# A change to a kernel

A Trainium2 kernel in raw Bass for eight cores. Each change is traced through the code before it is run; then its result is given, and at the end why.

## The inputs

From the reference program:

~~~python
D_MODEL = 2048
BATCH = 1
SEQ = 256
DEPTH = 1
HEAD_DIM = 128
MIX_WIDTH = D_MODEL
DIFF_WIDTH = MIX_WIDTH // 4
DIL_WIDTH = MIX_WIDTH - DIFF_WIDTH
N_DIL_HEADS = DIL_WIDTH // HEAD_DIM
DIL_CONFIGS = ((128, 1), (512, 4), (2048, 16))
DIL_BLOCK = 64
DIFF_QK_DIM = 64
DIFF_V_DIM = 2 * DIFF_QK_DIM
N_DIFF_HEADS = DIFF_WIDTH // DIFF_V_DIM
DIFF_QK_WIDTH = N_DIFF_HEADS * 2 * DIFF_QK_DIM
IN_WIDTH = 3 * DIL_WIDTH + 2 * DIFF_QK_WIDTH + DIFF_WIDTH
Q_BLOCK = 128
ROPE_THETA = 500000.0
ROPE_FRACTION = 4
PEER_HEADS = 8
PEER_N_KEYS = 128
PEER_N_EXPERTS = PEER_N_KEYS * PEER_N_KEYS
PEER_KEY_DIM = 256
PEER_TOPK = 16
PEER_TOKEN_BLOCK = 64
LN_EPS = 1e-5
NEG_BIG = -1e30
DEEPNORM_ALPHA = (2.0 * DEPTH) ** 0.25
DEEPNORM_BETA = (8.0 * DEPTH) ** -0.25
kernel_name = "hybrid_dilated_diffattn_peer_encoder_layer"
_drawn_inputs = setup_inputs
def setup_inputs(seed: int = 0) -> dict:
    key = jax.random.key(seed)
    ks = jax.random.split(key, 20)
    f32 = jnp.float32
    def nrm(k, shape, scale):
        return jax.random.normal(k, shape, f32) * scale
    col_scale = jnp.concatenate([
        jnp.ones((2 * DIL_WIDTH,), f32), jnp.full((DIL_WIDTH,), DEEPNORM_BETA, f32),
        jnp.ones((2 * DIFF_QK_WIDTH,), f32), jnp.full((DIFF_WIDTH,), DEEPNORM_BETA, f32)])
    return {
        "x": nrm(ks[0], (BATCH, SEQ, D_MODEL), 1.0),
        "ln_emb_g": 1.0 + nrm(ks[1], (D_MODEL,), 0.02),
        "ln_emb_b": nrm(ks[2], (D_MODEL,), 0.02),
        "w_in": nrm(ks[3], (DEPTH, D_MODEL, IN_WIDTH), D_MODEL ** -0.5) * col_scale,
        "dil_norm_g": 1.0 + nrm(ks[4], (DEPTH, HEAD_DIM), 0.02),
        "lambda_q1": nrm(ks[5], (DEPTH, DIFF_QK_DIM), 0.1),
        "lambda_k1": nrm(ks[6], (DEPTH, DIFF_QK_DIM), 0.1),
        "lambda_q2": nrm(ks[7], (DEPTH, DIFF_QK_DIM), 0.1),
        "lambda_k2": nrm(ks[8], (DEPTH, DIFF_QK_DIM), 0.1),
        "subln_g": 1.0 + nrm(ks[9], (DEPTH, DIFF_V_DIM), 0.02),
        "w_out": nrm(ks[10], (DEPTH, MIX_WIDTH, D_MODEL), MIX_WIDTH ** -0.5 * DEEPNORM_BETA),
        "ln1_g": 1.0 + nrm(ks[11], (DEPTH, D_MODEL), 0.02),
        "ln1_b": nrm(ks[12], (DEPTH, D_MODEL), 0.02),
        "peer_w_query": nrm(ks[13], (DEPTH, D_MODEL, PEER_HEADS * PEER_KEY_DIM), D_MODEL ** -0.5),
        "peer_sub_keys": nrm(ks[14], (DEPTH, PEER_HEADS, 2, PEER_N_KEYS, PEER_KEY_DIM // 2), (PEER_KEY_DIM // 2) ** -0.5),
        "peer_u": nrm(ks[15], (DEPTH, PEER_N_EXPERTS, D_MODEL), D_MODEL ** -0.5),
        "peer_v": nrm(ks[16], (DEPTH, PEER_N_EXPERTS, D_MODEL), DEEPNORM_BETA),
        "ln2_g": 1.0 + nrm(ks[17], (DEPTH, D_MODEL), 0.02),
        "ln2_b": nrm(ks[18], (DEPTH, D_MODEL), 0.02),
    }
def setup_inputs(seed=0):
    import zlib
    import numpy as np
    out = dict(_drawn_inputs(seed))
    spreads = {}
    factors = {'lambda_q1': 8.0, 'subln_g': 3.18, 'ln2_g': 2.822, 'ln2_b': 2.841}
    for name, (base, spread) in spreads.items():
        noise = np.random.default_rng([zlib.crc32(name.encode()), seed]).standard_normal(out[name].shape)
        drawn = base * np.exp(spread * noise) if base else spread * noise
        out[name] = __import__('jax').numpy.asarray(drawn.astype(out[name].dtype))
    for name, factor in factors.items():
        out[name] = (out[name] * factor).astype(out[name].dtype)
    return out
~~~

## The kernel

This version passes the check below. Parts that the changes do not touch are left out, as marked.

~~~python
import math
import numpy as np
import concourse.bass as bass
from concourse import mybir
from concourse.alu_op_type import AluOpType as ALU
F32 = mybir.dt.float32
U32 = mybir.dt.uint32
I32 = mybir.dt.int32
ACT = mybir.ActivationFunctionType
AX_X = mybir.AxisListType.X
CORES = 8
P = 128
D = 2048
S = 256
OWN = S // CORES
T = S // P
KT = D // P
N = P // OWN
W = D // N
PER = W // P
DH = 128
DIL_HEADS = 12
DIFF_HEADS = 4
HEADS = DIL_HEADS + DIFF_HEADS
GROUPS = HEADS // N
DIFF_DQ = 64
ROPE_THETA = 500000.0
HALF_DIL = DH // 4 // 2
HALF_DIFF = DIFF_DQ // 4 // 2
ROPE_W = 2 * HALF_DIL + 2 * HALF_DIFF
ROT = 2 * HALF_DIL
REST = DH - ROT
MAP_ROT, MAP_REST = ROT // 2, REST // 2
HEADS_ROT = PER * ROT
DIL_CONFIGS = ((128, 1), (512, 4), (2048, 16))
PEER_HEADS = 8
N_KEYS = 128
TOPK = 16
UNITS = PEER_HEADS // N
PICKS = UNITS * TOPK
LN_EPS = 1e-5
ALPHA = 2.0 ** 0.25
LAM_INIT = 0.8 - 0.6 * math.exp(-0.0)
LOWEST = -3.0e38
HALVES = 2
HALF_W = W // HALVES
HALF_D = D // HALVES
assert MAP_ROT == 2 * HALF_DIFF and HEADS_ROT == P and DIFF_HEADS == N and GROUPS == PER
TILES = KT
ROT_TILES = D * HEADS * ROT // (P * D)
QUERY_TILES = TILES // GROUPS
KTS = KT // QUERY_TILES
BLOCK = 32
BLOCKS = REST // BLOCK
KEY_TILES = N * BLOCKS * BLOCK // P
BATCHES = GROUPS + 1
Q0 = ROT_TILES
FRONT = ROT_TILES + QUERY_TILES
GROUP = QUERY_TILES + KEY_TILES
V0 = Q0 + GROUPS * GROUP
O0, E0 = V0 + TILES, V0 + 2 * TILES
Z_AHEAD = 3
SLOTS = 16
LEAD = 8
BUNCH = 4
C_ROPE = 0
C_ROPEQ = C_ROPE + T * ROPE_W
C_IOTA = C_ROPEQ + ROPE_W
C_CHUNK = C_IOTA + TOPK
C_GAIN = C_CHUNK + N
C_BIAS = C_GAIN + KT
C_END = C_BIAS + KT
def row_group(n, block):
    return block + (block >= n)
def rot_tile(i):
    return 2 * i
def tile_of(n, r):
    return n - (n > r)
def core_order(core):
    return (np.arange(S) + OWN * core) % S
def shape_mask(core):
    pos = core_order(core)
    q, k = pos[:OWN, None], pos[None, :]
    count = np.zeros((OWN, S), np.int64)
    for window, dilation in DIL_CONFIGS:
        near = np.abs(q // dilation - k // dilation) <= window // (2 * dilation)
        count += near & (q % dilation == k % dilation)
    return np.where(count > 0, np.log(np.maximum(count, 1)), -1e30).astype(np.float32)
def shape_constants(core):
    c = np.zeros((P, C_GAIN), np.float32)
    part = np.arange(P)
    pos = core_order(core)
# ... lines 93 to 100 left out
    c[:, C_ROPEQ:C_IOTA] = np.tile(rope[:OWN], (N, 1))
# ... lines 102 to 105 left out
    def __init__(self, eng, sem):
        self.eng, self.sem, self.n = eng, sem, 0
    def step(self, ins):
        ins.then_inc(self.sem, 1)
        self.n += 1
        return self.n
    def done(self, ins):
        self.eng.wait_ge(self.sem, self.step(ins))
def encoder_layer(nc, x, constants, log_counts, w_k_rot, w_k, w_q, w_v, w_out, w_query, head_rows, ln_gains,
                  keys_t, peer_u, peer_v, out):
    KB = 1024
    at = [16512]
    def take(name, shape, dt=F32):
        size = 4 * int(np.prod(shape[1:]))
        t = nc.alloc_sbuf_tensor_at(name, shape, dt, offset=at[0])
        at[0] += size + -size % 32
        return t
    def over(name, shape, offset, dt=F32):
        return nc.alloc_sbuf_tensor_at(name, shape, dt, offset=offset)
    cst = take("cst", [P, C_END])
    made = take("made", [P, 3, P])
    mask = take("mask", [P, S])
# ... lines 128 to 141 left out
    emb_shift = take("emb_shift", [P, 1])
    diff_bias = take("diff_bias", [P, KT])
    den = take("den", [P, BATCHES])
    rden = take("rden", [P, BATCHES])
# ... lines 146 to 149 left out
    HT = at[0]
    hT = take("hT", [P, KT, S])
    QW = at[0]
    qw = take("qw", [P, D])
    qwT_even = take("qwT_even", [P, KT, P])
    STAGE = at[0]
    qwT_odd = take("qwT_odd", [P, KT, P])
    SMALL = at[0]
    kT = take("kT", [P, GROUPS, S])
    probs = take("probs", [P, BATCHES, S])
    OWN_ROWS = at[0]
    h1T = take("h1T", [P, PER, P])
    at[0] += -at[0] % 64
    RING = at[0]
# ... lines 164 to 184 left out
    k_rope_tmp = over("k_rope_tmp", [P, 2, 2, T * DIL_HEADS * HALF_DIL], QW)
    zT = over("zT", [P, KT, PER * P], HT)
    gain_rows = over("gain_rows", [P, W], STAGE + 4 * KB)
    gains = over("gains", [P, 4, W], QW + 8 * KB)
    PICK, KEYS = HT - 16 * KB, HT - 8 * KB
# ... lines 190 to 218 left out
    FREE_SLOTS = (QW + 8 * KB - HT) // (4 * D)
    ROW_SLOTS = FREE_SLOTS + SLOTS
    ALL_TILES = E0 + TILES
    LAST_TILES = ALL_TILES - SLOTS
    rows = [over(f"rows{i}", [P, D], HT + i * 4 * D if i < FREE_SLOTS else
                 RING + (LAST_TILES + i - FREE_SLOTS) % SLOTS * 4 * D) for i in range(ROW_SLOTS)]
    bank = [nc.alloc_psum_tensor(f"bank{b}", [P, W], F32) for b in range(8)]
    ident, same, chunkT = (made[:, i, :] for i in range(3))
    sem = nc.alloc_semaphore
    x_in = [[sem(f"x_in{t}_{i}") for i in range(2)] for t in range(T)]
    const_in, mask_in, head_row_in, gain_rows_in, keys_in = (sem(n) for n in (
        "const_in", "mask_in", "head_row_in", "gain_rows_in", "keys_in"))
    placed, shaped, const_spread, const_out = (sem(n) for n in ("placed", "shaped", "const_spread", "const_out"))
    w_in = [sem(f"w_in{s}") for s in range(SLOTS)]
    w_used = sem("w_used")
    fills, map_zeros = sem("fills"), sem("map_zeros")
    emb_var, emb_root, emb_shifted = sem("emb_var"), sem("emb_root"), sem("emb_shifted")
    first_normed, second_normed, own_ready, diff_bias_done = (sem(n) for n in (
        "first_normed", "second_normed", "own_ready", "diff_bias_done"))
    h_turned, h_copied, k_used = sem("h_turned"), sem("h_copied"), sem("k_used")
    k_out_act, k_out_dve, k_roped, k_turned, k_copied = (sem("k_" + n) for n in (
        "out_act", "out_dve", "roped", "turned", "copied"))
    lam_sums, lam_exps = sem("lam_sums"), sem("lam_exps")
    q_out_act, q_out_dve, q_roped, q_rest_turned, q_rest_copied, q_rot_turned, q_rot_copied = (sem("q_" + n) for n in (
        "out_act", "out_dve", "roped", "rest_turned", "rest_copied", "rot_turned", "rot_copied"))
    qw_stepped, qw_done, qw_act, qw_dve = (sem("qw_" + n) for n in ("stepped", "done", "out_act", "out_dve"))
    qw_turned, qwT_act, qwT_dve = sem("qw_turned"), sem("qwT_copied_act"), sem("qwT_copied_dve")
    scored, maxed, exped, weighed, p_turned = (sem("att_" + n) for n in (
        "scored", "maxed", "exped", "weighed", "turned"))
    pT_act, pT_dve = sem("att_copied_act"), sem("att_copied_dve")
    z_done, z_act, z_dve = sem("z_done"), sem("z_copied_act"), sem("z_copied_dve")
    o_done = sem("o_done")
    o_squares, o_eps, o_root, o_normed, o_turned, o_copied = (sem("o_" + n) for n in (
        "squares", "eps", "root", "normed", "turned", "copied"))
    gain_spread, gain_out = sem("gain_spread"), sem("gain_out")
    residual = sem("residual")
    wide_st, wide_sum, wide_var, wide_root = (sem("wide_" + n) for n in ("stats", "sums", "var", "root"))
    h1_done, h1_turned, h1_copied = sem("h1_done"), sem("h1_turned"), sem("h1_copied")
    e_out, e_turned, e_copied, ks_done, ks_out = (sem("query_" + n) for n in (
        "out", "turned", "copied", "scored", "scores_out"))
    x_spread, x_out = sem("x_spread"), sem("x_out")
    pick_shift, pick_exp, pick_ready = sem("pick_shift"), sem("pick_exp"), sem("pick_ready")
    row_in = [sem(f"row_in{s}") for s in range(ROW_SLOTS)]
    dotted, gelued, coef_ready, row_used = sem("dotted"), sem("gelued"), sem("coef_ready"), sem("row_used")
    half_ready, half_in = sem("half_ready"), [sem(f"half_in{i}") for i in range(HALVES)]
    eps_filled, last_mean = sem("eps_filled"), sem("last_mean")
    final_done, stored = sem("final_done"), sem("stored")
    def load(eng, tile):
        if tile < FRONT:
            i, j = divmod(tile, 2)
            source = w_k_rot[i] if j == 0 else w_q[i]
        elif tile < V0:
            g, j = divmod(tile - Q0, GROUP)
            source = w_q[g * QUERY_TILES + j] if j < QUERY_TILES else w_k[g * KEY_TILES + j - QUERY_TILES]
        else:
            source = next(array[tile - first] for array, first in (
                (w_query, E0), (w_out, O0), (w_v, V0)) if tile >= first)
        return eng.dma_start(slot(tile)[:], source).then_inc(w_in[tile % SLOTS], 16)
    def slot(tile):
        return ring[tile % SLOTS]
    def wait_tile(eng, tile):
        eng.wait_ge(w_in[tile % SLOTS], 16 * (tile // SLOTS + 1))
    def wait_used(eng, tile):
        i, j = divmod(tile, 2)
        if tile < FRONT and j == 0:
            eng.wait_ge(k_used, (i + 1) * (KT // ROT_TILES))
        elif tile < FRONT:
            eng.wait_ge(w_used, i + 1)
        else:
            eng.wait_ge(w_used, tile - ROT_TILES + 1)
    def rot_weights(kt):
        i, part = divmod(kt, KT // ROT_TILES)
        return ring[rot_tile(i)][:, part * HEADS * ROT:(part + 1) * HEADS * ROT]
    def u_at(k):
        return k if k < LEAD else 2 * k - LEAD
    def v_at(k):
        return LEAD + 1 + 2 * k if k < PICKS - LEAD else PICKS + k
    def pick_at(g):
        if g < LEAD:
            return True, g
        if g < 2 * PICKS - LEAD:
            return g % 2 == 0, (g + LEAD) // 2 if g % 2 == 0 else (g - LEAD) // 2
        return False, g - PICKS
    def wait_row(eng, g):
        eng.wait_ge(row_in[g % ROW_SLOTS], 16 * (g // ROW_SLOTS + 1))
    WARM_BANK = 5
    H_BANKS = (6, 7)
    K_BANKS, KT_BANKS = (2, 3), (4, 7)
    CONST_BANKS = K_BANKS
    Q_BANKS = (1, 7)
    QW_BANKS = (0, 1, 2, 3)
    TURN_BANKS = (5, 6)
    SCORE_BANK = 4
    P_BANKS = (0, 1)
    def turn_bank(j):
        return bank[H_BANKS[j % 2]][:]
    def query_tile(g, kt):
        return rot_tile(kt // KTS) + 1 if g == 0 else Q0 + g * GROUP + kt // KTS
    def group_of(b):
        return max(b - 1, 0)
    def key_tile(b, t):
        return Q0 + group_of(b) * GROUP + QUERY_TILES + t
    def wait_weighted(eng, b):
        if b == 0:
            eng.wait_ge(qw_done, 1)
        else:
            wait_used(eng, key_tile(b, KEY_TILES - 1))
    def blocks_of(b):
        return {0: (0, 1), 1: (1, 2)}.get(b, (0, 1, 2))
    def maps_of(g):
        return 2 if g == 0 else 1
    def batches_of(g):
        return slice(0, 2) if g == 0 else slice(g + 1, g + 2)
    def query_bank(g):
        return bank[Q_BANKS[0 if g == 0 else 1]]
    def queries_seen(g):
        return 4 + 3 * g
    def rest_turn_bank(g):
        return bank[TURN_BANKS[0]][:, 0:2 * P] if g == 0 else bank[Q_BANKS[1]][:, P:2 * P]
    def rot_turn_bank(g):
        return bank[TURN_BANKS[1]][:, 0:2 * P] if g == 0 else bank[Q_BANKS[1]][:, 2 * P:3 * P]
    def score_bank(b):
        return bank[Q_BANKS[1] if b == BATCHES - 1 else SCORE_BANK][:, 0:S]
    def qwT(b):
        return qwT_odd if b % 2 else qwT_even
    def wide_turn_bank(b, c):
        return bank[TURN_BANKS[(b * N + c) % 2]][:]
    def qwT_part(b, c):
        return (qwT(b)[:, c * PER:(c + 1) * PER, :],
                wide_turn_bank(b, c).rearrange("p (k q) -> p k q", k=PER))
    def wait_qwT(eng, b, c):
        eng.wait_ge(qwT_dve if c % 2 else qwT_act, b * N // 2 + c // 2 + 1)
    ALL, FIRST, LAST = slice(0, GROUPS * P), slice(0, (GROUPS - 1) * P), slice((GROUPS - 1) * P, GROUPS * P)
    def z_bank(d):
        return bank[(2, 3, 5, 4)[d % 4]]
    O_BANKS = (0, 1, 6, 7)
    X_BANKS = (0, 2, 4, 6)
    QUERY_BANK, QUERY_T_BANK, KEY_S_BANK = (3, 4), (5, 6), (7, 1)
    V_BANKS, FILL_BANK = (2, 4), 6
    FILLED_ROWS, FILLERS = 5, 2
    DIL_SCALE, DIFF_SCALE = DH ** -0.5, DIFF_DQ ** -0.5
    def token_rows(n):
        return slice(n * OWN, (n + 1) * OWN)
    with nc.Block() as block:
# ... lines 363 to 379 left out
        def _(pool):
# ... lines 381 to 394 left out
            for g in range(2 * PICKS):
# ... lines 396 to 403 left out
                if g == 2 * PICKS - 1:
                    pool.wait_ge(half_ready, 1)
                    v_halves = peer_v.rearrange("e (h c) -> (e h) c", h=HALVES)
                    for i in range(HALVES):
                        nc.gpsimd.indirect_dma_start(
                            rows[g % ROW_SLOTS][:, i * HALF_D:(i + 1) * HALF_D], None, v_halves,
                            bass.IndirectOffsetOnAxis(half_row[:, i:i + 1], 0)).then_inc(half_in[i], 16)
                    continue
                nc.gpsimd.indirect_dma_start(
                    rows[g % ROW_SLOTS][:], None, peer_u if of_u else peer_v,
                    bass.IndirectOffsetOnAxis(pick_row[:, k:k + 1], 0)).then_inc(row_in[g % ROW_SLOTS], 16)
        @block.scalar
        def _(act):
            act.dma_start(own_mask[:], log_counts).then_inc(mask_in, 16)
            act.dma_start(head_row[:], head_rows).then_inc(head_row_in, 16)
            act.wait_ge(x_in[0][0], 16)
            act.dma_start(cst[:], constants).then_inc(const_in, 16)
            act.wait_ge(emb_shifted, 1)
            for q in range(N):
# ... lines 423 to 429 left out
            nc.scalar.copy(lamv[:], bank[CONST_BANKS[1]][:, 2 * DH:4 * DH].rearrange("p (v d) -> p v d", v=4)
                           ).then_inc(const_out, 1)
            def with_gain(to, turned, d, bias):
                return nc.scalar.activation(to, turned, ACT.Identity, bias=bias,
                                            scale=cst[:, C_GAIN + d:C_GAIN + d + 1])
            act.wait_ge(const_in, 16)
            for j in range(KT // 2):
                act.wait_ge(h_turned, j + 1)
                for kt in (2 * j, 2 * j + 1):
                    with_gain(hT[:, kt, :], turn_bank(j)[:, kt % 2 * S:(kt % 2 + 1) * S], kt,
                              cst[:, C_BIAS + kt:C_BIAS + kt + 1]).then_inc(h_copied, 1)
            act.wait_ge(h_copied, KT)
            nc.scalar.activation(own[:], hT[:, :, 0:OWN], ACT.Copy, scale=ALPHA).then_inc(own_ready, 1)
            def queries_out(g):
                wait_used(act, query_tile(g, KT - 1))
                r, queries_of = slice(0, P // 2), query_bank(g)
                if g == 0:
                    for to, first, last in ((q_rest[r, 0, 0:80], 0, 80), (q_rest[r, 1, 80:DH], 80, DH)):
                        nc.scalar.activation(to, queries_of[r, first:last], ACT.Copy, scale=DIFF_SCALE).then_inc(q_out_act, 1)
                else:
                    nc.scalar.activation(q_rest[r, 0, :], queries_of[r, 0:DH], ACT.Copy, scale=DIL_SCALE
                                         ).then_inc(q_out_act, 1)
                for n in (0, 1):
                    nc.scalar.copy(q_turned[token_rows(n), :], queries_of[token_rows(n), n * ROT:(n + 1) * ROT]
                                   ).then_inc(q_out_act, 1)
            def queries_copied(g):
                act.wait_ge(q_rest_turned, g + 1)
                nc.scalar.copy(qT_rest[:, batches_of(g), :], rest_turn_bank(g).rearrange("p (b q) -> p b q", q=P)
                               ).then_inc(q_rest_copied, 1)
            def rotated_queries_copied(g):
                act.wait_ge(q_rot_turned, g + 1)
                nc.scalar.copy(qT_rot[:, batches_of(g), :], rot_turn_bank(g).rearrange("p (b q) -> p b q", q=P)
                               ).then_inc(q_rot_copied, 1)
            def qw_out(b):
                wait_weighted(act, b)
                act.wait_ge(qw_turned, b * N)
                for c in range(0, N, 2):
                    nc.scalar.copy(qw[:, c * W:(c + 1) * W], bank[QW_BANKS[c]][:]).then_inc(qw_act, 1)
            def qwT_out(b):
                for c in range(0, N, 2):
                    act.wait_ge(qw_turned, b * N + c + 1)
                    to, turned = qwT_part(b, c)
                    nc.scalar.copy(to, turned).then_inc(qwT_act, 1)
            def exponentials(b):
                act.wait_ge(maxed, b + 1)
                nc.scalar.activation(probs[:, b, :], probs[:, b, :], ACT.Exp, bias=neg_max[:, b:b + 1], scale=-1.0,
                                     accum_out=den[:, b:b + 1]).then_inc(exped, 1)
# ... lines 477 to 492 left out
            qw_out(2)
            rotated_queries_copied(1)
            qwT_out(2)
            queries_out(2)
            queries_copied(2)
            exponentials(1)
            qw_out(3)
            rotated_queries_copied(2)
            qwT_out(3)
            queries_out(3)
            queries_copied(3)
            exponentials(2)
            qw_out(4)
            rotated_queries_copied(3)
            qwT_out(4)
            exponentials(3)
            def probs_out(part, columns):
                act.wait_ge(p_turned, part + 1)
                nc.scalar.copy(probsT[:, 0, columns], bank[P_BANKS[0]][:, columns]).then_inc(pT_act, 1)
            probs_out(0, FIRST)
            exponentials(BATCHES - 1)
            for j in range(4):
                act.dma_start(gain_rows[j * OWN:j * OWN + N, :], ln_gains[:, j]).then_inc(gain_rows_in, 16)
            probs_out(1, LAST)
            for d in range(0, KT, 2):
                act.wait_ge(z_done, d + 1)
                if d == 0:
                    act.wait_ge(diff_bias_done, 1)
                with_gain(zT[:, d, P:], z_bank(d)[:, P:], d, cst[:, C_BIAS + d:C_BIAS + d + 1]).then_inc(z_act, 1)
                with_gain(zT[:, d, 0:P], z_bank(d)[:, 0:P], d, diff_bias[:, d:d + 1]).then_inc(z_act, 1)
            for i, b in enumerate(O_BANKS):
                act.wait_ge(o_done, i + 1)
                nc.scalar.activation(square[:, i, :], bank[b][:, 0:DH], ACT.Square, accum_out=sumsq[:, i:i + 1]
                                     ).then_inc(o_squares, 1)
            act.wait_ge(o_turned, 1)
            nc.scalar.copy(mixT[:], bank[0][:].rearrange("p (i q) -> p i q", i=PER)).then_inc(o_copied, 1)
            for j in range(4):
                act.wait_ge(gain_spread, j + 1)
                if j == 2:
                    nc.scalar.activation(gains[:, j, :], bank[2 + j][:], ACT.Copy, scale=-0.5).then_inc(gain_out, 1)
                else:
                    nc.scalar.copy(gains[:, j, :], bank[2 + j][:]).then_inc(gain_out, 1)
            act.wait_ge(h1_turned, 1)
            nc.scalar.copy(h1T[:], bank[2][:].rearrange("p (i q) -> p i q", i=PER)).then_inc(h1_copied, 1)
            for u in range(UNITS):
                wait_used(act, E0 + (u + 1) * KT // UNITS - 1)
                nc.scalar.copy(query[:, 2 * u:2 * u + 2, :], bank[QUERY_BANK[u]][:, 0:2 * P].rearrange(
                    "p (c e) -> p c e", c=2)).then_inc(e_out, 1)
                act.wait_ge(e_turned, u + 1)
                nc.scalar.copy(queryT[:, 2 * u:2 * u + 2, :], bank[QUERY_T_BANK[u]][:, 0:2 * P].rearrange(
                    "p (c q) -> p c q", c=2)).then_inc(e_copied, 1)
                act.wait_ge(ks_done, u + 1)
                nc.scalar.copy(key_s[:, u, :, :], bank[KEY_S_BANK[u]][:, 0:2 * N_KEYS].rearrange(
# ... lines 546 to 566 left out
        def _(dve):
# ... lines 568 to 574 left out
            def half_stats(t, i):
                dve.wait_ge(x_in[t][i], 16)
                for q in (2 * i, 2 * i + 1):
                    n = step_of(nc.vector.bn_stats(emb_stats[:, t, q, :], h[:, t, q * 512:(q + 1) * 512]))
                return n
            def variance(t, n):
                dve.wait_ge(chain.sem, n)
                done(nc.vector.bn_aggr(meanvar[:, t, :], emb_stats[:, t, :, :]))
                nc.vector.tensor_scalar(rstd[:, t, 0:1], meanvar[:, t, 1:2], LN_EPS, None, ALU.add).then_inc(emb_var, 1)
            half_stats(0, 0)
            variance(0, half_stats(0, 1))
# ... lines 586 to 595 left out
            def rotation(x1, x2, cos, sin, tmp1, tmp2, last=None):
                def sines():
                    step_of(nc.vector.tensor_tensor(tmp1, x1, sin, ALU.mult))
                    done(nc.vector.tensor_tensor(tmp2, x2, sin, ALU.mult))
                def cosines():
                    step_of(nc.vector.tensor_tensor(x1, x1, cos, ALU.mult))
                    done(nc.vector.tensor_tensor(x2, x2, cos, ALU.mult))
                def sums():
                    step_of(nc.vector.tensor_tensor(x1, x1, tmp2, ALU.subtract))
                    ins = nc.vector.tensor_tensor(x2, x2, tmp1, ALU.add)
                    if last is None:
                        step_of(ins)
                    else:
                        ins.then_inc(last, 1)
                return [sines, cosines, sums]
            def key_rotation(first, heads, width, half, tab, tmp):
                v = k_rows[:, :, first:first + heads * width].rearrange("p t (a w) -> p t a w", w=width)
                tabs = cst[:, C_ROPE:C_ROPEQ].rearrange("p (t w) -> p t w", t=T)
                shape = [P, T, heads, half]
                cos, sin = (tabs[:, :, tab + c * half:tab + (c + 1) * half].unsqueeze(2).broadcast_to(shape)
                            for c in range(2))
                tmps = [tmp[:, c, 0:T * heads * half].rearrange("p (t a w) -> p t a w", t=T, a=heads)
                        for c in range(2)]
                return rotation(v[:, :, :, 0:half], v[:, :, :, half:2 * half], cos, sin, *tmps, k_roped)
# ... lines 620 to 632 left out
            def query_rotation(g):
# ... lines 634 to 636 left out
                shape = [P, maps, half]
                cos, sin = (cst[:, C_ROPEQ + tab + k * half:C_ROPEQ + tab + (k + 1) * half].unsqueeze(1)
                            .broadcast_to(shape) for k in range(2))
                tmp = [q_rope_tmp[:, k, :].rearrange("p (a w) -> p a w", a=maps) for k in range(2)]
# ... lines 641 to 645 left out
                for m in range(maps):
                    part = slice(m * width, (m + 1) * width)
                    shape = [P, N, width]
                    nc.vector.scalar_tensor_tensor(
                        q_rot[:, m, :, part], q_turned[:, part].unsqueeze(1).broadcast_to(shape),
                        DIFF_SCALE if g == 0 else DIL_SCALE,
                        cst[:, C_CHUNK:C_CHUNK + N].unsqueeze(2).broadcast_to(shape), ALU.mult, ALU.mult
                        ).then_inc(q_roped, 1)
            def qw_out(b):
                wait_weighted(dve, b)
                dve.wait_ge(qw_turned, b * N)
                for c in range(1, N, 2):
                    nc.vector.tensor_copy(qw[:, c * W:(c + 1) * W], bank[QW_BANKS[c]][:]).then_inc(qw_dve, 1)
            def qwT_out(b):
                for c in range(1, N, 2):
                    dve.wait_ge(qw_turned, b * N + c + 1)
                    to, turned = qwT_part(b, c)
                    nc.vector.tensor_copy(to, turned).then_inc(qwT_dve, 1)
            def maxima(b):
                dve.wait_ge(scored, b + 1)
                if group_of(b) > 0:
                    nc.vector.tensor_tensor_reduce(probs[:, b, :], score_bank(b), mask[:], -1.0, -LOWEST,
                                                   ALU.add, ALU.min, neg_max[:, b:b + 1]).then_inc(maxed, 1)
                else:
                    done(nc.vector.tensor_scalar(probs[:, b, :], score_bank(b), -1.0, None, ALU.mult))
                    nc.vector.tensor_reduce(neg_max[:, b:b + 1], probs[:, b, :], AX_X, ALU.min).then_inc(maxed, 1)
            def weigh(b):
                dve.wait_ge(exped, b + 1)
                done(nc.vector.reciprocal(rden[:, b:b + 1], den[:, b:b + 1]))
                if b == 1:
                    done(nc.vector.tensor_tensor(rden[:, b:b + 1], rden[:, b:b + 1], lams[:, 5:6], ALU.mult))
                    dve.wait_ge(weighed, b)
                    nc.vector.scalar_tensor_tensor(probs[:, b, :], probs[:, b, :], rden[:, b:b + 1], probs[:, b - 1, :],
                                                   ALU.mult, ALU.add).then_inc(weighed, 1)
                else:
                    nc.vector.tensor_scalar(probs[:, b, :], probs[:, b, :], rden[:, b:b + 1], None, ALU.mult
                                            ).then_inc(weighed, 1)
            def lambda_sums():
                dve.wait_ge(const_out, 3)
                for m in range(2):
                    done(nc.vector.tensor_tensor(lamv[:, 2 * m, :], lamv[:, 2 * m, :], lamv[:, 2 * m + 1, :], ALU.mult))
                    nc.vector.tensor_reduce(lams[:, m:m + 1], lamv[:, 2 * m, :], AX_X, ALU.add).then_inc(lam_sums, 1)
                step_of(nc.vector.tensor_scalar(gain_h[:, 1, :], gain_h[:, 1, :], 1.0 - LAM_INIT, None, ALU.mult))
            def lambda_difference():
                dve.wait_ge(lam_exps, 1)
                done(nc.vector.tensor_tensor(lams[:, 4:5], lams[:, 3:4], lams[:, 2:3], ALU.subtract))
                done(nc.vector.tensor_scalar(lams[:, 5:6], lams[:, 4:5], LAM_INIT, None, ALU.subtract))
                done(nc.vector.tensor_scalar(lams[:, 6:7], lams[:, 5:6], 1.0, None, ALU.add))
                nc.vector.tensor_scalar(diff_bias[:], cst[:, C_BIAS:C_BIAS + KT], lams[:, 6:7], None, ALU.mult
                                        ).then_inc(diff_bias_done, 1)
            dve.wait_ge(map_zeros, 2)
            queries_out(0)
# ... lines 698 to 721 left out
            qw_out(2)
            qwT_out(2)
            queries_out(2)
            maxima(1)
            query_rotation(2)
            weigh(1)
            qw_out(3)
            qwT_out(3)
            queries_out(3)
            maxima(2)
            query_rotation(3)
            weigh(2)
            qw_out(4)
            qwT_out(4)
            maxima(3)
            weigh(3)
            def probs_out(part, columns):
                dve.wait_ge(p_turned, part + 1)
                nc.vector.tensor_copy(probsT[:, 1, columns], bank[P_BANKS[1]][:, columns]).then_inc(pT_dve, 1)
            probs_out(0, FIRST)
            maxima(BATCHES - 1)
            weigh(BATCHES - 1)
            probs_out(1, LAST)
            for d in range(1, KT, 2):
                dve.wait_ge(z_done, d + 1)
                if d == 1:
                    dve.wait_ge(diff_bias_done, 1)
                for c, bias in ((slice(P, GROUPS * P), cst[:, C_BIAS + d:C_BIAS + d + 1]),
                                (slice(0, P), diff_bias[:, d:d + 1])):
                    nc.vector.tensor_scalar(zT[:, d, c], z_bank(d)[:, c], cst[:, C_GAIN + d:C_GAIN + d + 1], bias,
                                            ALU.mult, ALU.add).then_inc(z_dve, 1)
            dve.wait_ge(o_squares, PER)
            nc.vector.tensor_scalar(rms[:, 0, :], sumsq[:], 1.0 / DH, LN_EPS, ALU.mult, ALU.add).then_inc(o_eps, 1)
            dve.wait_ge(o_root, 1)
            for i, b in enumerate(O_BANKS):
                nc.vector.scalar_tensor_tensor(mixed[:, i, :], bank[b][:, 0:DH], rms[:, 1, i:i + 1],
                                               gain_h[:, 1 if i == 0 else 0, :], ALU.mult, ALU.mult).then_inc(o_normed, 1)
            def first_norm(source, sums):
                done(nc.vector.bn_stats(wide_stats[:], source[:]))
                nc.vector.tensor_tensor(wide_spread[:], wide_stats[:].unsqueeze(1).broadcast_to([P, N, 6]),
                                        cst[:, C_CHUNK:C_CHUNK + N].unsqueeze(2).broadcast_to([P, N, 6]), ALU.mult
                                        ).then_inc(wide_st, 1)
                dve.wait_ge(wide_sum, 1)
                done(nc.vector.bn_aggr(meanvar[:, 0, :], sums.rearrange("p (n s) -> p n s", n=N)))
                nc.vector.tensor_scalar(rstd[:, 0, 0:1], meanvar[:, 0, 1:2], LN_EPS, None, ALU.add).then_inc(wide_var, 1)
                dve.wait_ge(gain_out, 4)
                done(nc.vector.scalar_tensor_tensor(h1[:], source[:], meanvar[:, 0, 0:1], gains[:, 0, :],
                                                    ALU.subtract, ALU.mult))
                dve.wait_ge(wide_root, 1)
                nc.vector.scalar_tensor_tensor(h1[:], h1[:], rstd[:, 0, 1:2], gains[:, 1, :],
                                               ALU.mult, ALU.add).then_inc(h1_done, 1)
            def last_norm(sums):
                halves = [slice(i * HALF_W, (i + 1) * HALF_W) for i in range(HALVES)]
# ... lines 775 to 779 left out
                nc.vector.tensor_tensor(last_spread[:], last_stats[:].rearrange("p h s -> p (h s)").unsqueeze(1)
                                        .broadcast_to(shape),
                                        cst[:, C_CHUNK:C_CHUNK + N].unsqueeze(2).broadcast_to(shape), ALU.mult
                                        ).then_inc(wide_st, 1)
                dve.wait_ge(wide_sum, 2)
                nc.vector.bn_aggr(meanvar[:, 0, :], sums.rearrange("p (n s) -> p n s", n=HALVES * N)).then_inc(last_mean, 1)
                dve.wait_ge(last_mean, 1)
                step_of(nc.vector.tensor_scalar(rstd[:, 0, 0:1], meanvar[:, 0, 1:2], LN_EPS, None, ALU.add))
                for c, b in zip(halves, V_BANKS):
                    step_of(nc.vector.scalar_tensor_tensor(final[:, c], bank[b][:, 0:HALF_W], meanvar[:, 0, 0:1],
# ... lines 790 to 796 left out
                for c in halves:
                    nc.vector.scalar_tensor_tensor(final[:, c], final[:, c], root[:, 3:4], gains[:, 3, c],
                                                   ALU.mult, ALU.add).then_inc(final_done, 1)
            wait_used(dve, O0 + KT - 1)
            first_norm(bank[1], bank[0][:, 0:N * 6])
            for u in range(UNITS):
# ... lines 803 to 817 left out
                done(nc.vector.tensor_tensor(cand[:, u], tv[:, 0, :].unsqueeze(2).broadcast_to([P, TOPK, TOPK]),
                                             tv[:, 1, :].unsqueeze(1).broadcast_to([P, TOPK, TOPK]), ALU.add))
                for c in range(2):
                    n = step_of(nc.vector.max_index(ti[:, c, 8:16], tv[:, c, 8:16], sv[:, c, :]))
# ... lines 822 to 833 left out
                done(nc.vector.tensor_tensor(
                    pick_eq[:], cst[:, C_IOTA:C_IOTA + TOPK].unsqueeze(1).unsqueeze(1).broadcast_to(shape),
                    pick_ijf[:, u].unsqueeze(3).broadcast_to(shape), ALU.is_equal))
                done(nc.vector.tensor_tensor(pick_eq[:], pick_eq[:], top_if[:, u].unsqueeze(2).broadcast_to(shape),
                                             ALU.mult))
                done(nc.vector.tensor_reduce(pick_n[:, u], pick_eq[:], AX_X, ALU.add))
                done(nc.vector.scalar_tensor_tensor(pick_id[:, u], pick_n[:, u, 0, :], float(N_KEYS), pick_n[:, u, 1, :],
                                                    ALU.mult, ALU.add))
                nc.vector.tensor_copy(pick_row[:, k], pick_id[:, u]).then_inc(pick_ready, 1)
                nc.vector.tensor_tensor(gate_e[:, k], pv, pv[:, 0:1].broadcast_to([P, TOPK]), ALU.subtract
# ... lines 844 to 849 left out
            def coefficients(i):
                k = slice(i * BUNCH, (i + 1) * BUNCH)
                dve.wait_ge(gelued, i + 1)
                done(nc.vector.tensor_tensor(coef[:, k], acts[:, k], gate[:, k], ALU.mult))
                shape = [P, BUNCH, OWN]
                nc.vector.tensor_tensor(spread_coef[:, k, :], same[:, 0:OWN].unsqueeze(1).broadcast_to(shape),
                                        coef[:, k].unsqueeze(2).broadcast_to(shape), ALU.mult).then_inc(coef_ready, 1)
            nc.vector.tensor_scalar(final[:], h1[:], ALPHA, None, ALU.mult).then_inc(residual, 1)
            dve.wait_ge(x_out, N)
            for k in range(PICKS):
                wait_row(dve, u_at(k))
                u_rows = rows[u_at(k) % ROW_SLOTS]
                nc.vector.tensor_tensor_reduce(u_rows[:], u_rows[:], x_rep[:], 1.0, 0.0, ALU.mult, ALU.add,
                                               pre[:, k:k + 1]).then_inc(dotted, 1)
                if k >= BUNCH and k % BUNCH == 1:
                    coefficients(k // BUNCH - 1)
                if k == TOPK + 2:
                    nc.vector.memset(eps[:], LN_EPS).then_inc(eps_filled, 1)
                    for i in range(HALVES):
                        n = step_of(nc.vector.tensor_scalar(half_id[:, i:i + 1], pick_id[:, UNITS - 1, TOPK - 1:TOPK],
                                                            float(HALVES), float(i), ALU.mult, ALU.add))
                    dve.wait_ge(chain.sem, n)
                    nc.vector.tensor_copy(half_row[:], half_id[:]).then_inc(half_ready, 1)
# ... lines 873 to 875 left out
        def _(pe):
            def tiles_of_32(out_bank, stationary, tile, start, stop):
                for n in range(N):
                    ins = nc.tensor.matmul(out_bank[n * OWN:(n + 1) * OWN, :], stationary,
                                           tile[:, n * W:(n + 1) * W], start=start, stop=stop)
                return ins
            def turn_wide(out_bank, src):
                for i in range(PER):
                    ins = nc.tensor.transpose(out_bank[:, i * P:(i + 1) * P], src[:, i * P:(i + 1) * P], ident)
                return ins
# ... lines 886 to 895 left out
            def turn_h(j):
                pe.wait_ge(first_normed, j // 2 + 1)
                pe.wait_ge(second_normed, j + 1)
                if j >= len(H_BANKS):
                    pe.wait_ge(h_copied, 2 * (j - len(H_BANKS) + 1))
                for k in range(2):
                    kt = 2 * j + k
                    for t in range(T):
                        ins = nc.tensor.transpose(turn_bank(j)[:, k * S + t * P:k * S + (t + 1) * P],
                                                  h[:, t, kt * P:(kt + 1) * P], ident)
                ins.then_inc(h_turned, 1)
            def rotated_keys(j):
                if j == 0:
                    pe.wait_ge(const_out, 3)
                for k in range(2):
                    kt = 2 * j + k
                    wait_tile(pe, rot_tile(kt // (KT // ROT_TILES)))
                    for t, b in enumerate(K_BANKS):
                        ins = nc.tensor.matmul(bank[b][:], hT[:, kt, t * P:(t + 1) * P], rot_weights(kt),
                                               start=(kt == 0), stop=(kt == KT - 1))
                    ins.then_inc(k_used, 1)
            def queries(g, first, last):
                for kt in range(first, last):
                    if kt % KTS == 0:
                        wait_tile(pe, query_tile(g, kt))
                    for n in range(N):
                        c = (kt % KTS * N + n) * DH
                        ins = nc.tensor.matmul(query_bank(g)[n * OWN:(n + 1) * OWN, 0:DH], hT[:, kt, 0:OWN],
                                               slot(query_tile(g, kt))[:, c:c + DH], start=(kt == 0), stop=(kt == KT - 1))
                    if kt % KTS == KTS - 1:
                        ins.then_inc(w_used, 1)
# ... lines 927 to 936 left out
            def turn_queries(g):
                pe.wait_ge(q_out_act, queries_seen(g))
                pe.wait_ge(q_out_dve, queries_seen(g))
                for m in range(maps_of(g)):
                    ins = nc.tensor.transpose(rest_turn_bank(g)[:, m * P:(m + 1) * P], q_rest[:, m, :], ident)
                ins.then_inc(q_rest_turned, 1)
            def turn_rotated_queries(g):
                pe.wait_ge(q_roped, g + 2)
                if g == 0:
                    wait_qwT(pe, 0, N - 1)
                for m in range(maps_of(g)):
                    ins = nc.tensor.transpose(rot_turn_bank(g)[:, m * P:(m + 1) * P],
                                              q_rot[:, m].rearrange("p n w -> p (n w)"), ident)
                ins.then_inc(q_rot_turned, 1)
            turn_queries(0)
            def turn_keys():
                pe.wait_ge(k_roped, 2)
                for n in range(N):
                    for t in range(T):
                        c = n % 2 * S + t * P
                        ins = nc.tensor.transpose(bank[KT_BANKS[n // 2]][:, c:c + P],
                                                  k_rows[:, t, n * HEADS_ROT:(n + 1) * HEADS_ROT], ident)
                    if n % 2 == 1:
                        ins.then_inc(k_turned, 1)
            def weights_of_queries(b, between=None):
# ... lines 962 to 971 left out
                for step in range(N):
                    if step > 0:
                        pe.wait_ge(qw_stepped, b * (N - 1) + step)
                    for r in range(N):
                        rows_r, c = slice(r * BLOCK, (r + 1) * BLOCK), (r - step) % N
                        for n in range(N):
                            if r not in [row_group(n, block) for block in blocks_of(b)]:
                                continue
                            first = left[n, c] == len(blocks_of(b))
                            left[n, c] -= 1
# ... lines 982 to 994 left out
            def turn_weights(b, c):
                pe.wait_ge(qw_dve if c % 2 else qw_act, b * N // 2 + c // 2 + 1)
                if b * N + c >= 2:
                    wait_qwT(pe, *divmod(b * N + c - 2, N))
                if b == 1 and c == 1:
                    pe.wait_ge(q_rot_copied, 1)
                turn_wide(wide_turn_bank(b, c), qw[:, c * W:(c + 1) * W]).then_inc(qw_turned, 1)
# ... lines 1002 to 1019 left out
            def turn_probs(g):
                pe.wait_ge(weighed, g + 2)
                for k in range(T):
                    ins = nc.tensor.transpose(bank[P_BANKS[k]][:, g * P:(g + 1) * P], probs[:, g + 1, k * P:(k + 1) * P],
                                              ident)
                return ins
            def turn_first_probs(kt):
                if kt == KT // 2:
                    for g in range(GROUPS - 1):
                        ins = turn_probs(g)
                    ins.then_inc(p_turned, 1)
# ... lines 1031 to 1035 left out
            def scores_of(b):
                return lambda step: scores(b, first=step, last=step + 1)
            def beside(b):
                g, turns, products = b + 1, (4, 7, 9, 12), (3, 5, 8, 10)
                def step(kt):
                    if kt == 3:
                        turn_rotated_queries(b)
                    if kt in turns:
                        turn_weights(b + 1, turns.index(kt))
                    if kt in products:
                        i = products.index(kt)
                        if i == 0 and g > 1:
                            pe.wait_ge(q_rot_copied, g)
                        queries(g, i * KTS, (i + 1) * KTS)
                    if kt == KT - 1:
                        turn_queries(g)
                return step
            STEPS = N - 1
            scores(0, beside(0))
            weights_of_queries(2, scores_of(1))
            scores(1, beside(1), first=STEPS)
            weights_of_queries(3, scores_of(2))
            scores(2, beside(2), first=STEPS)
            weights_of_queries(4, scores_of(3))
            turn_rotated_queries(3)
            scores(3, lambda kt: turn_weights(4, (kt - 5) // 3) if kt in (5, 8, 11, 14) else None, first=STEPS)
            scores(4, turn_first_probs)
            def weigh_tokens(d, columns):
                for k in range(T):
                    ins = nc.tensor.matmul(z_bank(d)[:, columns], h[:, k, d * P:(d + 1) * P], probsT[:, k, columns],
                                           start=(k == 0), stop=(k == T - 1))
                return ins
            pe.wait_ge(pT_act, 1)
            pe.wait_ge(pT_dve, 1)
            weigh_tokens(0, FIRST)
            turn_probs(GROUPS - 1).then_inc(p_turned, 1)
            for d in range(1, Z_AHEAD):
                weigh_tokens(d, FIRST)
            pe.wait_ge(pT_act, 2)
            pe.wait_ge(pT_dve, 2)
            def whole_z(d):
                if d >= 4:
                    pe.wait_ge(z_act if d % 2 == 0 else z_dve, 2 * (d // 2 - 1))
                weigh_tokens(d, LAST if d < Z_AHEAD else ALL).then_inc(z_done, 1)
            def values(kt):
                wait_tile(pe, V0 + kt)
                pe.wait_ge(z_act if kt % 2 == 0 else z_dve, 2 * (kt // 2 + 1))
                for i, b in enumerate(O_BANKS):
                    for n in range(N):
                        c = (i * N + n) * DH
                        ins = nc.tensor.matmul(bank[b][n * OWN:(n + 1) * OWN, 0:DH],
                                               zT[:, kt, i * P + n * OWN:i * P + (n + 1) * OWN],
                                               slot(V0 + kt)[:, c:c + DH], start=(kt == 0), stop=(kt == KT - 1))
                    if kt == KT - 1:
                        ins.then_inc(o_done, 1)
                if kt < KT - 1:
                    ins.then_inc(w_used, 1)
            BEHIND = 1
            for d in range(KT + BEHIND):
                if d < KT:
                    whole_z(d)
                if d >= BEHIND:
                    values(d - BEHIND)
            def spread_gains(which):
                for j in which:
                    rows_j = slice(j * OWN, j * OWN + N)
                    nc.tensor.matmul(bank[2 + j][:], chunkT[rows_j, :], gain_rows[rows_j, :], start=True, stop=True
                                     ).then_inc(gain_spread, 1)
            pe.wait_ge(gain_rows_in, 64)
            pe.wait_ge(z_act, KT)
            pe.wait_ge(z_dve, KT)
            spread_gains((0, 1))
            for i in range(PER):
                pe.wait_ge(o_normed, i + 1)
                ins = nc.tensor.transpose(bank[0][:, i * P:(i + 1) * P], mixed[:, i, :], ident)
                if i == 0:
                    ins.then_inc(w_used, 1)
            ins.then_inc(o_turned, 1)
            spread_gains((2,))
            pe.wait_ge(own_ready, 1)
            for kt in range(KT):
                n, i = divmod(kt, PER)
                nc.tensor.matmul(bank[1][n * OWN:(n + 1) * OWN, i * P:(i + 1) * P], own[:, kt, :], ident,
                                 start=(i == 0), stop=False)
            spread_gains((3,))
            pe.wait_ge(o_copied, 1)
            for kt in range(KT):
                i, n = divmod(kt, N)
                wait_tile(pe, O0 + kt)
                tiles_of_32(bank[1], mixT[:, i, n * OWN:(n + 1) * OWN], slot(O0 + kt), False, kt == KT - 1
                            ).then_inc(w_used, 1)
            def sum_stats(which, out_ap, spread):
                pe.wait_ge(wide_st, which + 1)
                nc.tensor.matmul(out_ap, same, spread[:].rearrange("p n s -> p (n s)"), start=True, stop=True
                                 ).then_inc(wide_sum, 1)
# ... lines 1131 to 1134 left out
            def spread_tokens(parts):
                for n in parts:
                    r = slice(n * OWN, (n + 1) * OWN)
                    nc.tensor.matmul(bank[X_BANKS[n]][:], same[r, :], h1[r, :], start=True, stop=True).then_inc(x_spread, 1)
# ... lines 1139 to 1175 left out
            def weigh_half(k, i):
                for n in range(N):
                    c = i * HALF_D + n * HALF_W
                    ins = nc.tensor.matmul(bank[V_BANKS[i]][n * OWN:(n + 1) * OWN, 0:HALF_W], spread_coef[:, k, :],
                                           rows[v_at(k) % ROW_SLOTS][:, c:c + HALF_W], start=False, stop=k == PICKS - 1)
                return ins
# ... lines 1182 to 1195 left out
def kernel(x, ln_emb_g, ln_emb_b, w_in, dil_norm_g, lambda_q1, lambda_k1, lambda_q2, lambda_k2, subln_g, w_out,
# ... lines 1197 to 1202 left out
    def tiles(m):
        return a(np.asarray(m).reshape(TILES, P, D))
    def by_rotation(dil_part, diff_part):
        dil_part = dil_part.reshape(D, DIL_HEADS, DH)
        diff_part = diff_part.reshape(D, DIFF_HEADS, 2, DIFF_DQ)
        rot = np.concatenate([diff_part[..., :MAP_ROT].reshape(D, DIFF_HEADS, ROT), dil_part[:, :, :ROT]], axis=1)
        rest = np.concatenate([diff_part[..., MAP_ROT:].reshape(D, DIFF_HEADS, REST), dil_part[:, :, ROT:]], axis=1)
        return rot.reshape(D, GROUPS, N, ROT), rest.reshape(D, GROUPS, N, BLOCKS, BLOCK)
# ... lines 1211 to 1242 left out
    args = [nc.dram_tensor(n, in_maps[0][n].shape, F32, kind="ExternalInput").ap() for n in order]
    args.append(nc.dram_tensor("wide_out", (P, W), F32, kind="ExternalOutput").ap())
# ... lines 1245 to 1249 left out
~~~

## The check

Each version is built for the chip and then run in the instruction-level simulator with its race detector on. The run must end, and the outputs must be finite and agree with the reference within bounds. A version can fail by a data race, a semaphore race, a deadlock, NaN or inf, wrong values, a read of memory that it has not written, or a refusal by the build. The simulator fills memory that was never written with NaN and refuses most reads of bytes that still belong to an earlier tile.

## Change 1, to the kernel above

~~~diff
--- before.py
+++ after.py
@@ -59,7 +59,7 @@
 GROUP = QUERY_TILES + KEY_TILES
 V0 = Q0 + GROUPS * GROUP
 O0, E0 = V0 + TILES, V0 + 2 * TILES
-Z_AHEAD = 3
+Z_AHEAD = 2
 SLOTS = 16
 LEAD = 8
 BUNCH = 4
@@ -246,6 +246,7 @@
     scored, maxed, exped, weighed, p_turned = (sem("att_" + n) for n in (
         "scored", "maxed", "exped", "weighed", "turned"))
     pT_act, pT_dve = sem("att_copied_act"), sem("att_copied_dve")
+    z_begun = sem("z_begun")
     z_done, z_act, z_dve = sem("z_done"), sem("z_copied_act"), sem("z_copied_dve")
     o_done = sem("o_done")
     o_squares, o_eps, o_root, o_normed, o_turned, o_copied = (sem("o_" + n) for n in (
@@ -513,13 +514,17 @@
             exponentials(BATCHES - 1)
             for j in range(4):
                 act.dma_start(gain_rows[j * OWN:j * OWN + N, :], ln_gains[:, j]).then_inc(gain_rows_in, 16)
+            def first_group(d):
+                with_gain(zT[:, d, 0:P], z_bank(d)[:, 0:P], d, diff_bias[:, d:d + 1]).then_inc(z_act, 1)
+            act.wait_ge(diff_bias_done, 1)
+            act.wait_ge(z_begun, 1)
+            first_group(0)
             probs_out(1, LAST)
             for d in range(0, KT, 2):
                 act.wait_ge(z_done, d + 1)
-                if d == 0:
-                    act.wait_ge(diff_bias_done, 1)
                 with_gain(zT[:, d, P:], z_bank(d)[:, P:], d, cst[:, C_BIAS + d:C_BIAS + d + 1]).then_inc(z_act, 1)
-                with_gain(zT[:, d, 0:P], z_bank(d)[:, 0:P], d, diff_bias[:, d:d + 1]).then_inc(z_act, 1)
+                if d > 0:
+                    first_group(d)
             for i, b in enumerate(O_BANKS):
                 act.wait_ge(o_done, i + 1)
                 nc.scalar.activation(square[:, i, :], bank[b][:, 0:DH], ACT.Square, accum_out=sumsq[:, i:i + 1]
@@ -1067,13 +1072,15 @@
                 return ins
             pe.wait_ge(pT_act, 1)
             pe.wait_ge(pT_dve, 1)
-            weigh_tokens(0, FIRST)
+            weigh_tokens(0, FIRST).then_inc(z_begun, 1)
             turn_probs(GROUPS - 1).then_inc(p_turned, 1)
             for d in range(1, Z_AHEAD):
                 weigh_tokens(d, FIRST)
             pe.wait_ge(pT_act, 2)
             pe.wait_ge(pT_dve, 2)
             def whole_z(d):
+                if d == 0:
+                    pe.wait_ge(z_act, 1)
                 if d >= 4:
                     pe.wait_ge(z_act if d % 2 == 0 else z_dve, 2 * (d // 2 - 1))
                 weigh_tokens(d, LAST if d < Z_AHEAD else ALL).then_inc(z_done, 1)
~~~

### Trace

1. The hunks, in order.
 - `Z_AHEAD` goes from 3 to 2. It bounds the early loop `range(1, Z_AHEAD)` and picks `LAST` or `ALL` in `whole_z`.
 - A new semaphore `z_begun` is added.
 - ScalarE: the first-group copy of d=0 (bank 2 columns 0:128 into `zT[:, 0, 0:P]`) moves ahead of `probs_out(1, LAST)`, behind waits on `diff_bias_done` and `z_begun`. For d>0 the copy stays in the loop.
 - TensorE: `weigh_tokens(0, FIRST)` increments `z_begun`, and `whole_z(0)` waits `z_act >= 1`.

2. `Z_AHEAD`. `z_bank(d)` is bank (2, 3, 5, 4)[d % 4]. Before: d=0,1,2 had `FIRST` (0:384) early and `LAST` (384:512) in `whole_z`. Now d=1 alone runs in the loop, beside d=0. `whole_z(0)` and `whole_z(1)` write `LAST`; `whole_z(2)` writes `ALL`, since `2 < 2` is false. Every d still gets 512 columns with k=0 starting and k=1 stopping. No column is skipped or summed twice: 0 and 1 are 384+128, and 2 to 15 are 512.
 Is bank 5 free for `whole_z(2)`? Its last earlier use is `wide_turn_bank(4, c)` for c=0 and 2. It was written early in the old version; now it is written later on the same in-order PE stream, so every wait that came before still comes before.

3. Start flags in bank 2. `LAST` at k=0 has start=True, which clears the written-bits of the whole bank but keeps the data. Columns 0:384 were closed by k=1 of `FIRST`, and nothing adds to them later. Columns 128:384 are read after that clear; columns 0:128 are now read before it. Both reads get finished sums.

4. Semaphore `z_begun`: created once, incremented once. `weigh_tokens` returns `ins`, the k=1 matmul, so the increment rides on the last writer of bank 2's `FIRST`. MATMULs complete in program order, by the Trainium skill's TensorE page, so k=0 has landed too. The sole wait is ACT's `wait_ge(z_begun, 1)`. Is there room for one more? The printed lists give about 130 with `ROW_SLOTS` = 3+16 = 19 (`FREE_SLOTS` = (16+8) KiB / 8 KiB), against the 256 on the core, of which some are reserved. The few others in unseen lines are not likely to close that gap.

5. Bank collision on bank 2. After `z_begun`, PE issues `turn_probs(3)` (banks 0 and 1, columns 384:512), then `weigh_tokens(1, FIRST)` (bank 3), then waits `pT_act` 2, `pT_dve` 2, then in `whole_z(0)` `pe.wait_ge(z_act, 1)`. Its next bank 2 write is behind that wait. The first `z_act` increment is the one attached to `first_group(0)`, so it fires after the bank 2 read is done. This matters because any PE write against an ACT read of one bank collides whatever the columns; the wait covers it.
 Does DVE touch bank 2 then? DVE is in `maxima(4)` (bank 7: `score_bank(BATCHES - 1)`), `weigh(4)` (SBUF), `probs_out(1)` (bank 1), then waits `z_done` 2. None is bank 2.
 ACT's own later read of bank 2 columns 128:512 waits `z_done` 1, which `whole_z(0)` attaches to its last matmul. In between, PE moves to bank 3 and bank 5, and bank 2 is rewritten at d=4 behind `z_act >= 2`.

6. `z_act` counting. Sequence: first_group(0)=1, `P:` of d=0 =2, d=2 gives 3 and 4, d=4 gives 5 and 6, ..., d=14 gives 15 and 16. Waits: `whole_z(4)` 2*(2-1)=2, both copies of d=0; `whole_z(6)` 4; `whole_z(14)` 12, both of d=10, the previous user of bank 5. `values(0)` waits 2, `values(2)` 4, `values(14)` 16. Afterwards `wait_ge(z_act, KT)` = 16. All increments come from ACT, a strict FIFO engine, so a count names one prefix. Swapping the two copies inside d=0 leaves each threshold of 2 meaning the same pair. For d=2 onwards the order is `P:` then first group, as before.

7. Could the early ACT waits close a cycle? ACT: `probs_out(0)` (p_turned 1), `exponentials(4)` (maxed 5), DMAs of gains (their waits unchanged), `diff_bias_done` 1, `z_begun` 1, `first_group(0)`, `probs_out(1)` (p_turned 2).
 PE: waits pT_act 1 and pT_dve 1, gives `z_begun`, then `turn_probs(3)` waits `weighed` 5. DVE reaches `weigh(4)` after exped 5, which ACT gives before the new waits. So p_turned reaches 2 whatever `first_group(0)` does. `z_begun` needs only pT_act 1 and pT_dve 1, both given earlier. `whole_z(0)` waits on z_act 1, which needs `z_begun` and `diff_bias_done` only. No edge points back.

8. `diff_bias_done`. Its increment is in `lambda_difference()`, whose call is among left-out DVE lines. Could it come after DVE's wait for `z_done` 2, which would make the earlier ACT wait hang? DVE's stream from `qw_out(2)` down to the d loop is printed and has no such call, while `weigh(1)` there already reads `lams[:, 5:6]`. The loop's own wait at d=1 needs the increment earlier on the same engine. So the call lies before `qw_out(2)`, and depends on `lam_exps`, far upstream. The bias operand is therefore written before `first_group(0)` reads it.

9. Bytes of `zT[:, 0, 0:P]`. `zT` sits at HT, 16*512*4 = 32 KiB, over `hT`, `qw` and `qwT_even`. The moved write covers HT to HT+512, that is `hT[:, 0, 0:128]`. Readers of that: PE's `rotated_keys`, `scores` (body partly left out) and the queries, all issued before `weigh_tokens(0, FIRST)`, so `z_begun` orders them. The `own` copy is ACT's own; `z_begun` covers it too, since PE gives that after its wait for `pT_act` 1, which a later ACT copy gives. The earliest cross-engine writer of the same area is ACT itself through `with_gain`. Later d writes still wait for `z_done`.
 Could `probsT`, `h` or `probs` overlap these bytes, since they are still read after the moved write? `probsT` and `h` are read by `weigh_tokens` up to d=15 while `zT` fills from d=0 in the passing arrangement, which only works if they are disjoint. `probs` is a `take` past `kT`, beyond `zT`'s end at STAGE. `gain_rows` starts at STAGE + 4 KiB, also beyond. DVE's concurrent `weigh(4)` touches `probs`, `den` and `rden` only.

10. Transposes and the last probabilities. `turn_probs(3)` writes banks 0 and 1 after pT_act 1 and pT_dve 1, so the `FIRST` reads are done. ACT now reads bank 2 while PE writes bank 0: different banks. `probs_out(1)` still waits p_turned 2, and `whole_z` still waits pT 2 from both engines before it reads the `LAST` columns. `values(0)` writes bank 0 after that too.

11. Operands: `first_group` uses the same activation with a [P, 1] SBUF bias and scale and a PSUM source, fp32 throughout; `d` is passed as an argument, so no closure picks up a stale index. `z_act` keeps its total, so nothing downstream changes.

12. Weighing: no fault was found. The riskiest new access is ACT's read of bank 2 between the two parts of that bank's product; `z_begun` on the k=1 matmul closes its front and `pe.wait_ge(z_act, 1)` in `whole_z(0)` closes its back. The overwrite of `hT[:, 0, 0:128]` is ordered by the same `z_begun`. The forecast is that the version passes.

Verdict before the run: it passes the check (chance of passing: 94 in 100).

### Result

The version passed the check. It also gave the right result on a Trainium2 chip.

## Why change 1 passed

A near version failed with a data race:

~~~text
PsumBankConflict: PSUM bank conflict (core 0): DVE READ(bank2) and the earlier Activation READ(bank2) both use PSUM bank 2, partitions 0-31, and nothing orders them: the earlier instruction is Activation instruction #82 and engine DVE is only synchronized with Activation instructions through #81.
Prior Instruction I-736 : ACT Activation wait:S[z_done]>=1 out=[dt.float32@zT_116_set+128:[[8192, 128], [1, 384]]] in=[dt.float32@bank2_set+128:[[512, 128], [1, 384]], dt.float32@cst_49_set+180:[[196, 128], [1, 1]], dt.float32@cst_49_set+164:[[196, 128], [1, 1]], 0] func=ActivationFunctionType.Identity  update:S[z_copied_act]++1
[cut]
~~~

From that version to this one (the hunks that bear on the fault; 4 others are left out):

~~~diff
--- before.py
+++ after.py
@@ -514,12 +515,15 @@
             for j in range(4):
                 act.dma_start(gain_rows[j * OWN:j * OWN + N, :], ln_gains[:, j]).then_inc(gain_rows_in, 16)
+            def first_group(d):
+                with_gain(zT[:, d, 0:P], z_bank(d)[:, 0:P], d, diff_bias[:, d:d + 1]).then_inc(z_act, 1)
+            act.wait_ge(diff_bias_done, 1)
+            act.wait_ge(z_begun, 1)
+            first_group(0)
             probs_out(1, LAST)
             for d in range(0, KT, 2):
                 act.wait_ge(z_done, d + 1)
                 with_gain(zT[:, d, P:], z_bank(d)[:, P:], d, cst[:, C_BIAS + d:C_BIAS + d + 1]).then_inc(z_act, 1)
-                if d == 0:
-                    act.wait_ge(diff_bias_done, 1)
-                    continue
-                with_gain(zT[:, d, 0:P], z_bank(d)[:, 0:P], d, diff_bias[:, d:d + 1]).then_inc(z_act, 1)
+                if d > 0:
+                    first_group(d)
             for i, b in enumerate(O_BANKS):
                 act.wait_ge(o_done, i + 1)
@@ -744,10 +748,8 @@
             weigh(BATCHES - 1)
             probs_out(1, LAST)
-            dve.wait_ge(z_done, 1)
-            dve.wait_ge(diff_bias_done, 1)
-            nc.vector.tensor_scalar(zT[:, 0, 0:P], z_bank(0)[:, 0:P], cst[:, C_GAIN:C_GAIN + 1], diff_bias[:, 0:1],
-                                    ALU.mult, ALU.add).then_inc(z_dve, 1)
             for d in range(1, KT, 2):
                 dve.wait_ge(z_done, d + 1)
+                if d == 1:
+                    dve.wait_ge(diff_bias_done, 1)
                 for c, bias in ((slice(P, GROUPS * P), cst[:, C_BIAS + d:C_BIAS + d + 1]),
                                 (slice(0, P), diff_bias[:, d:d + 1])):
~~~

The place most easily broken is bank 2, which holds product 0. TensorE, ScalarE and VectorE may not use one bank on the same partitions at once; the Trainium skill's PSUM page counts read against read, and the message applies that rule.

Here every read of bank 2 for d=0 is ScalarE's: `first_group(0)` reads columns 0:128, and the loop reads `z_bank(d)[:, P:]` after `z_done`. One queue does both, so they cannot meet. `weigh_tokens(0, FIRST).then_inc(z_begun, 1)` puts the early read after the matmuls. `pe.wait_ge(z_act, 1)` in `whole_z(0)` keeps the 384:512 write behind it.

The near version gave columns 0:128 to VectorE: after `dve.wait_ge(z_done, 1)` it ran `nc.vector.tensor_scalar(zT[:, 0, 0:P], z_bank(0)[:, 0:P], ...)`. ScalarE's read of 128:512 waits for the same `z_done` count, and nothing ordered the two. The message names that read: I-736, `bank2_set+128`, 384 elements, `wait:S[z_done]>=1`, against a DVE read of bank 2. Disjoint columns do not help. The change kept the first-group copy on ScalarE and moved it earlier. Dropping `z_begun` or the `z_act` wait was not run.

The trace in hindsight. The forecast was right. Step 5 decided it: it covered TensorE's write against ScalarE's read, and listed VectorE's work to show that it leaves bank 2 alone, which is the condition that the near version broke. Recounted: `z_act` reaches 16, `whole_z(14)` waits 12, `FREE_SLOTS` is 3, and the printed semaphores come to about 130. Step 8 inferred the place of the `lambda_difference()` call and step 9 the last readers of `hT` from partly left-out code; step 9 also took the disjointness of `probsT` and `h` from the passing arrangement. The pass settles these for the checker, and the correct chip run agrees.

To carry over. When the evacuation of one PSUM bank is split in time or between engines, list every engine's reads and writes of that bank, reads against reads included. Check that each pair on different engines that shares a 32-partition quadrant has a wait, whatever columns they touch.
